# A change to a kernel

A Trainium2 kernel in raw Bass. Each change is traced through the code before it is run; then its result is given, and at the end why.

## The inputs

From the reference program:

~~~python
D_MODEL = 1024
BATCH = 1
SEQ = 512
DEPTH = 2
DEC_BATCH = 1
DEC_SEQ = 256
PAST_LEN = 128
GRID_W = 64
HEAD_DIM = 64
ROPE_THETA = 10000.0
NORM_EPS = 1e-6
Q_BLOCK = 128
A_Q_HEADS = 4
A_KV_HEADS = 2
CONV_CH = 256
CONV_WIDTH = 31
C_Q_HEADS = 4
C_KV_HEADS = 2
WINDOW = 128
GLA_HEADS = 4
GLA_DK = 64
GLA_DV = 64
GLA_RANK = 16
GLA_TAU = 16.0
GLA_CHUNK = 64
N_BRANCH = 4
BRANCH_W = 256
N_EXPERTS = 16
EXPERT_FF = 1024
EC_CAPACITY = 2
PLE_DIM = 256
A_COLS = (A_Q_HEADS + 2 * A_KV_HEADS) * HEAD_DIM
B_COLS = 2 * CONV_CH
C_COLS = (C_Q_HEADS + 2 * C_KV_HEADS) * HEAD_DIM
D_COLS = GLA_HEADS * (2 * GLA_DK + 2 * GLA_DV) + 2 * GLA_RANK
G_COLS = N_BRANCH * D_MODEL
IN_COLS = A_COLS + B_COLS + C_COLS + D_COLS + G_COLS
kernel_name = 'hybrid_parallel_encoder_ec_moe'
F32 = jnp.float32
~~~

The reference program's inputs, by name, type and shape:

~~~text
x_prompt: float32 [1, 512, 1024]
x_sample: float32 [1, 256, 1024]
p_prompt: float32 [2, 1, 512, 256]
p_sample: float32 [2, 1, 256, 256]
norm_mix: float32 [2, 1024]
w_in: float32 [2, 1024, 6688]
qk_norm: float32 [2, 2, 64]
sink_logit: float32 [2, 4]
conv_dw: float32 [2, 31, 256]
conv_dw_b: float32 [2, 256]
conv_ln_g: float32 [2, 256]
conv_ln_b: float32 [2, 256]
gla_w2: float32 [2, 2, 16, 256]
gla_b2: float32 [2, 2, 256]
gla_norm: float32 [2, 64]
w_branch: float32 [2, 4, 256, 1024]
w_out: float32 [2, 1024, 1024]
norm_ffn: float32 [2, 1024]
w_router: float32 [2, 1024, 16]
w_gate_e: float32 [2, 16, 1024, 1024]
w_up_e: float32 [2, 16, 1024, 1024]
w_down_e: float32 [2, 16, 1024, 1024]
norm_ple: float32 [2, 1024]
w_ple_gate: float32 [2, 1024, 1024]
w_ple_proj: float32 [2, 256, 1024]
norm_final: float32 [1024]
~~~

## The kernel

This version passes the check below. Parts that the changes do not touch are left out, as marked.

~~~python
from contextlib import ExitStack
import concourse.bass as bass
from concourse import mybir
import numpy as np
F32 = mybir.dt.float32
F32R = mybir.dt.float32r
I32 = mybir.dt.int32
U32 = mybir.dt.uint32
ALU = mybir.AluOpType
ACT = mybir.ActivationFunctionType
AX = mybir.AxisListType
DEPTH, D, SEQ, DEC = 2, 1024, 512, 256
TOK = SEQ + DEC
NT = TOK // 128
GROUPS = [(0, SEQ // 128), (SEQ // 128, NT)]
TILE_GROUP = [GROUPS[0]] * (SEQ // 128) + [GROUPS[1]] * (DEC // 128)
KT = D // 128
HD = 64
EPS = 1e-6
UC = 2592
IN_COLS = UC + 4 * D
# ... lines 22 to 24 left out
NE, CAPP, CAPS = 16, 2 * SEQ // 16, 2 * DEC // 16
CAP = CAPP + CAPS
# ... lines 27 to 37 left out
S_P = S_E + ES * NE
# ... lines 39 to 41 left out
LAND = [(R_E[j] + ES * NE // RING + (j < 8)) * 16 for j in range(RING)]
RAW, SPLIT = 8, 4
NF, FRAW, FSPLIT = NB * D // 128, 3, 2
F_ROPE, F_Z, F_ATT, F_CONV, F_GLA, F_SCAN, F_GLB, F_TAIL = 0, 5, 7, 16, 18, 24, 25, 31
NTAP = 8
F_UNITS = [n for n in range(48) if n >= 16 or n % 4 == 0]
T_N0, T_G, T_P, T_N1 = 0, 12, 24, 30
# ... lines 49 to 55 stand in the diff
AD_P, ADPL = 12, 24
K_ID = 0
K_WM = 128
K_CUM = K_WM + 384
K_IND = K_CUM + 6 * 128
K_GM = K_IND + 2
# ... lines 62 to 69 stand in the diff
    c[:, K_WM + 256:K_WM + 384] = np.where(i[None, :] <= i[:, None], 0, -1e30)
    same = (i[:, None] // 64) == (i[None, :] // 64)
    j, q = i[:, None], i[None, :]
# ... lines 73 to 77 left out
    for n, m in enumerate(mats):
        c[:, K_CUM + n * 128:K_CUM + (n + 1) * 128] = np.asarray(m, np.float32) / 16
# ... lines 80 to 85 left out
    def tables(pos, dim):
        inv = np.float32(10000.0) ** (-np.arange(0, dim, 2, dtype=np.float32) / np.float32(dim))
        a = pos.astype(np.float32)[:, None] * inv[None, :]
        return np.cos(a), np.sin(a)
    s = np.arange(SEQ)
# ... lines 91 to 93 left out
    ca = np.concatenate([rc, rc, cc, cc], 1)
    sa = np.concatenate([-rs, rs, -cs, cs], 1)
    cp = np.concatenate([tc, tc], 1)
    sp = np.concatenate([-ts, ts], 1)
# ... lines 98 to 100 left out
def build(nc, x_p, x_s, p_p, p_s, norm_mix, w_in, qk_norm, sink, conv_w, conv_b, ln_g, ln_b, gla_w2, gla_b2,
          gla_norm, w_branch, w_out, norm_ffn, w_router, w_gate, w_up, w_down, norm_ple, w_pg, w_pp,
          norm_final, consts, y_p, y_s):
    ctx = ExitStack()
    with ctx:
        def sb(name, shape, dt=F32):
            return ctx.enter_context(nc.sbuf_tensor(name, shape, dt))
        def sem(name):
            return ctx.enter_context(nc.semaphore(name))
        x_d = nc.dram_tensor("x_res", [TOK, D], F32).ap()
        g_d = nc.dram_tensor("gate_logits", [NF, 128, TOK], F32).ap()
        h2_d = nc.dram_tensor("h2_rows", [TOK, D], F32).ap()
        cst = sb("cst", [128, K_N])
# ... lines 114 to 122 left out
        wr = sb("wr", [128, KT, NE])
# ... lines 124 to 141 left out
        M0 = U0 + (NT * UC * 4 + 31) // 32 * 32
        MIX = 45568
        END = M0 + MIX + TOK * 4
        fence = sb("fence", [128, (END - base) // 4])
        assert nc.sbuf_base <= nc.sbuf_usable_end
        def at(name, shape, off, dt=F32):
            return nc.alloc_sbuf_tensor_at(name, shape, dt, offset=off)
        raw = [at(f"raw{i}", [128, 1024], R0 + i * 4096) for i in range(RAW)]
        raw += [at(f"raw{RAW + i}", [128, 1024], H0 + i * 4096) for i in range(RING - RAW)]
        hT = [at(f"hT{n}", [128, KT, TOK], H0 + n * KT * TOK * 4, F32R) for n in range(2)]
        merged = at("merged", [128, KT, TOK], H0 + KT * TOK * 4)
        u = at("u", [128, NT, UC], U0)
        rows = at("rows", [128, NT, D], U0)
        gain = at("gain", [128, D], U0 + NT * D * 4)
        pp = at("pp", [128, NT, D], U0 + (NT * D + D) * 4)
        xnb = at("xnb", [128, 2, D], U0 + (2 * NT * D + D) * 4)
        prow = at("prow", [128, NT, PLE], U0 + (2 * NT * D + D) * 4)
        h2b = pp
        h2t = [raw[4 + n][:].rearrange("p (k n) -> p k n", n=128) for n in range(4)]
        gsig = at("gsig", [128, NT, 512], M0 + 4 * 8192)
        whi = [at(f"whi{n}", [128, 1024], M0 + n * 4096, F32R) for n in range(SPLIT)]
        wlo = [at(f"wlo{n}", [128, 1024], M0 + (SPLIT + n) * 4096, F32R) for n in range(SPLIT)]
        oT = [at(f"oT{n}", [128, 2, TOK], M0 + 4 * 8192 + n * 2 * TOK * 4, F32R) for n in range(2)]
        ur = at("ur", [128, NT, UC], U0, F32R)
        ublk = u[:, :, 0:2048].rearrange("p t (b h n) -> p t b h n", h=2, n=256)
        urblk = ur[:, :, 0:2048].rearrange("p t (b h n) -> p t b h n", h=2, n=256)
        gates0 = at("gates0", [128, NB, NT, 128], M0 + 4 * 8192)
        gates = (gates0, u[:, :, 2048:2560].rearrange("p t (i n) -> p i t n", n=128))
        fhi = [at(f"fhi{n}", [128, KT, 128], R0 + (4 + 2 * n) * 4096, F32R) for n in range(FSPLIT)]
        flo = [at(f"flo{n}", [128, KT, 128], R0 + (5 + 2 * n) * 4096, F32R) for n in range(FSPLIT)]
        fout = [raw[3][:, 0:TOK], at("fout1", [128, TOK], M0 + MIX)[:]]
        e_at = [H0 + 4 * 4096, H0 + 2 * KT * TOK * 4]
        def moe(name, shape, dt=F32):
            n = 4
            for v in shape[1:]:
                n *= v
            off = e_at[0]
            e_at[0] = (off + n + 31) // 32 * 32
            assert e_at[0] <= e_at[1]
            return at(name, shape, off, dt)
        xe = moe("xe", [CAP, D])
        xeT = [moe(f"xeT{n}", [128, KT, CAP], F32R) for n in range(2)]
# ... lines 184 to 189 stand in the diff
        lsm = moe("lsm", [128, NT])
        scores = moe("scores", [64 + NE, DEC])
        upper = moe("upper", [NE, 2, CAPP])
# ... lines 193 to 200 stand in the diff
        top = moe("top", [64 + NE, CAPP])
        topi = moe("topi", [64 + NE, CAPP], U32)
        m_at = [M0]
        def mix(name, shape, dt=F32):
# ... lines 205 to 209 left out
            assert m_at[0] <= M0 + MIX, name
            return at(name, shape, off, dt)
# ... lines 212 to 251 left out
        m_at[0] = M0
        la = at("la", [128, NT, 512], M0 + 4 * 8192)
# ... lines 254 to 258 left out
        BOTH = m_at[0] - M0
# ... lines 260 to 262 left out
        w3 = at("w3", [98, 512], M0 + BOTH, F32R)
        assert m_at[0] <= M0 + 4 * 8192
        PS = ctx.enter_context(nc.psum_tensor("PS", [128, 8, 512], F32))
# ... lines 266 to 271 left out
        s_xin = [sem(f"s_xin{i}") for i in range(NT)]
# ... lines 273 to 282 left out
        s_thi = sem("s_thi")
        s_tlo = sem("s_tlo")
        s_acc = sem("s_acc")
        s_ea = sem("s_ea")
# ... lines 287 to 339 left out
        s_ga = sem("s_ga")
        s_sil = sem("s_sil")
        s_hid = sem("s_hid")
# ... lines 343 to 349 stand in the diff
        w_out_f = w_out.rearrange("l k n -> (l k) n")
        wg_f = w_gate.rearrange("l e k n -> (l e k) n")
        wu_f = w_up.rearrange("l e k n -> (l e k) n")
# ... lines 353 to 364 left out
        def branch_bank(k):
            kind, m = T_UNITS[k]
            return PS[:, (4, 3, 5)[m] if kind == "D" else 3, :].rearrange("p (k n) -> p k n", n=256)
# ... lines 368 to 377 left out
        P_DVE, P_ACT = 3, 9
        def pp_bank(n):
            return (1, 4, 5)[n % 3]
# ... lines 381 to 387 stand in the diff
            return {F_Z + 1: 2, F_CONV + 1: 4}.get(f, 6)
        def gate_evicted(l, f):
# ... lines 390 to 392 left out
        def wait_alone(eng, sem_, value):
            value = eng.to_reg(value)
            eng.wait_ge(s_cst, 16)
            eng.wait_ge(sem_, value)
        def accumulated(eng, chunks, step_, t):
            if t < NT - 1:
                eng.wait_ge(s_acc, chunks * (NT - 1) + (t + 1))
            else:
                eng.wait_ge(s_used, step_ + (1 + SPLIT))
        @block.sync
        def _(sp):
            def fetch(j, src, r0, nk, c0, n):
                sp.dma_start(cols(raw[j], nk, n),
                             src[bass.ds(r0, nk * 128), :][:, bass.ds(c0, n)].rearrange("(k p) n -> p k n", p=128)
# ... lines 407 to 410 left out
            def load_x(t, l=0):
                src = x_d[t * 128:(t + 1) * 128, :]
                if l == 0:
                    src = x_p[0, t * 128:(t + 1) * 128, :] if t < 4 else x_s[0, (t - 4) * 128:(t - 3) * 128, :]
                sp.dma_start(rows[:, t, :], src).then_inc(s_xin[t], 16)
            load_x(0)
            sp.dma_start(gain[:], norm_mix[0:1, :].broadcast_to([128, D])).then_inc(s_id, 16)
            sp.dma_start(cst[:, 0:128], consts[:, 0:128]).then_inc(s_id, 16)
            for l in range(DEPTH):
                for ck in range(NCH):
                    for j in range(4):
                        load(l * SPL + ck * 4 + j, ck % 2 * 4 + j, w_in_f, l * D + j * 256, 2, ck * CW, CW)
                        if l == 0 and ck == 0 and j == 0:
                            load_x(1)
                    if l == 0 and ck == 0:
                        for t in range(2, NT):
                            load_x(t)
                        sp.dma_start(cst[:, 128:K_N], consts[:, 128:K_N]).then_inc(s_cst, 16)
                def load_gate(f):
# ... lines 430 to 433 left out
                    sp.dma_start(raw[f % FRAW][:].rearrange("p (k n) -> p k n", n=128),
                                 w_in_f[bass.ds(l * D, D), UC + f % NB * D + f // NB * 128:UC + f % NB * D + f // NB * 128 + 128]
                                 .rearrange("(k p) n -> p k n", p=128)).then_inc(s_fraw[f % FRAW], 16)
                def load_branch(g):
                    sp.wait_ge(s_lo, l * SPL + (S_G + g + 1))
                    sp.dma_start(raw[g][:].rearrange("p (k n) -> p k n", n=128),
                                 w_br_f[bass.ds(l * (NB * 256), NB * 256), g * 128:(g + 1) * 128]
# ... lines 441 to 469 left out
                for g in range(2, 10):
                    if g < 8:
                        load_gates(g)
                    if g >= 2:
                        j = g - 2
                        load(l * SPL + (S_O + j), j, w_out_f, l * D + (j % 4) * 256, 2, (j // 4) * 512, 512)
# ... lines 476 to 480 left out
                for n, (src, t0, nt) in enumerate(((p_p, 0, 4), (p_s, 4, 2))):
                    sp.dma_start(prow[:, t0:t0 + nt, :],
                                 src.rearrange("l a s d -> (l a s) d")[bass.ds(l * (nt * 128), nt * 128), :]
                                 .rearrange("(t p) d -> p t d", p=128)).then_inc(s_pin, 16)
# ... lines 485 to 488 left out
                def expert(e, s):
                    if s < 16:
                        fetch(s % RING, (wg_f, wu_f)[s // 4 % 2], l * (NE * D) + e * D + s % 4 * 256, 2, s // 8 * 512, 512)
                    else:
                        j = s - 16
                        fetch(s % RING, wd_f, l * (NE * FF) + e * FF + (j // 4 * 512 + j % 2 * 256), 2, j // 2 % 2 * 512, 512)
# ... lines 495 to 504 left out
                store_row(NT - 1)
                for s in range(1, 4):
# ... lines 507 to 515 stand in the diff
                with sp.Fori(0, NE - 1) as e:
# ... lines 517 to 528 stand in the diff
                sp.dma_start(dst, rows[:, t, :]).then_inc(s_yo, 16)
            sp.wait_ge(s_yo, 16 * NT)
        @block.gpsimd
        def _(pool):
            def wait(s, value):
                if isinstance(value, int):
                    pool.wait_ge(s, value)
                else:
                    wait_alone(pool, s, value)
            def load_gain(row):
                pool.dma_start(gain[:], row.broadcast_to([128, D])).then_inc(s_gain, 16)
            def store_x(ed):
                for t in range(NT):
                    wait(s_ed, ed + (t + 1))
                    pool.dma_start(x_d[t * 128:(t + 1) * 128, :], rows[:, t, :]).then_inc(s_xst[t], 16)
            def stored(n):
                for t in range(NT):
                    wait(s_xst[t], n * 16)
# ... lines 547 to 551 left out
            for l in range(DEPTH):
                wait(s_ea, l * AAPL + 6 + 6)
                for k in range(2):
                    src = qk_norm.rearrange("l k d -> l (k d)")[bass.ds(l, 1), k * HD:(k + 1) * HD]
                    for h in ((0, 1, 2, 3) if k == 0 else (4, 5)):
                        pool.dma_start(gqk[:, h, :], src.broadcast_to([128, HD])).then_inc(s_small, 16)
                pool.dma_start(sink_b[:], sink[bass.ds(l, 1), :].broadcast_to([128, 4])).then_inc(s_small, 16)
                pool.dma_start(cw[:], conv_w.rearrange("l c w -> (l c) w")[bass.ds(l * 256, 256), :]
                               .rearrange("(h p) w -> p h w", p=128)).then_inc(s_small, 16)
                pool.dma_start(cb[:], conv_b.rearrange("l (c o) -> (l c) o", o=1)[bass.ds(l * 256, 256), :]
                               .rearrange("(h p) o -> p (h o)", p=128), allow_slow_non_contiguous=True).then_inc(s_small, 16)
                pool.dma_start(lng[:], ln_g[bass.ds(l, 1), :].broadcast_to([128, 256])).then_inc(s_small, 16)
                pool.dma_start(lnb[:], ln_b[bass.ds(l, 1), :].broadcast_to([128, 256])).then_inc(s_small, 16)
                pool.dma_start(gng[:], gla_norm[bass.ds(l, 1), :].broadcast_to([128, HD])).then_inc(s_small, 16)
                for k in range(3):
                    for n in range(2):
                        pool.dma_start(w2b[32 * k + 16 * n:32 * k + 16 * n + 16, 256 * n:256 * n + 256],
                                       gla_w2.rearrange("l n r c -> (l n r) c")[bass.ds(l * 32 + n * 16, 16), :]
                                       ).then_inc(s_small, 16)
                pool.dma_start(w2b[96:98, :], gla_b2.rearrange("l n c -> l (n c)")[bass.ds(l, 1), :]
                               .broadcast_to([2, 512])).then_inc(s_small, 16)
                pool.dma_start(wr[:], w_router.rearrange("l k n -> (l k) n")[bass.ds(l * D, D), :]
                               .rearrange("(k p) n -> p k n", p=128)).then_inc(s_small, 16)
                NSM = 20 * 16
                wait(s_small, l * NSM + NSM)
                wait(s_cst, 16)
                nc.gpsimd.tensor_scalar(gqk[:, 4:6, :], gqk[:, 4:6, :], 8.0, None, ALU.mult)
                nc.gpsimd.tensor_scalar(gng[:], gng[:], 8.0, None, ALU.mult).then_inc(s_smallx, 1)
                wait(s_ea, l * AAPL + 36 + 6)
                for t in range(NT):
# ... lines 582 to 593 left out
                    if t >= 2:
                        wait(s_tC, l * NT + t - 1)
                    nc.gpsimd.tensor_tensor(rC[:, t % 2], twice(c1), twice(c2), ALU.add)
                    pool.drain().then_inc(s_rC, 1)
                wait(s_tA, l * NT + NT)
                wait(s_tC, l * NT + NT)
                nc.gpsimd.memset(zT[:], 0.0).then_inc(s_zpad, 1)
                wait(s_ob, l * NT + NT)
# ... lines 602 to 605 left out
                for g in range(8):
                    G = gates[g % 2]
                    wait(s_gm[0], l * 8 + g + 1)
                    wait(s_gm[1], l * 8 + g + 1)
                    nc.gpsimd.tensor_tensor(G[:, 0], G[:, 0], G[:, 1], ALU.add).then_inc(s_ga1, 1)
                    pool.drain()
                    wait(s_gm[2], l * 8 + g + 1)
                    nc.gpsimd.tensor_tensor(G[:, 0], G[:, 0], G[:, 2], ALU.add).then_inc(s_ga2, 1)
                    pool.drain()
                    wait(s_gm[3], l * 8 + g + 1)
                    nc.gpsimd.tensor_tensor(merged[:, g, :].rearrange("p (t n) -> p t n", n=128), G[:, 0], G[:, 3],
                                            ALU.add).then_inc(s_mg, 1)
                wait(s_mg, l * 8 + 8)
                wait(s_used, l * SPL + (S_O + SPLIT))
                load_gain(norm_ffn[bass.ds(l, 1), :])
                store_x(l * ADPL + 6 + 6)
                wait(s_xn, l * 18 + 12)
                load_gain(norm_ple[bass.ds(l, 1), :])
                nc.gpsimd.memset(scores[:], -1.0).then_inc(s_scz, 1)
                stored(l * 2 + 1)
                for t in range(NT):
                    wait(s_h2[t], l * 16 + 16)
# ... lines 628 to 646 stand in the diff
                    store_x(l * ADPL + AD_P + 6 + 6)
                else:
                    load_gain(norm_final.rearrange("(a d) -> a d", a=1))
        @block.scalar
        def _(act):
            A = nc.scalar.activation
            act.drain().then_inc(s_thi, 2)
            act.drain().then_inc(s_ea, 6)
# ... lines 655 to 674 left out
            def mean_square(t):
                A(xnb[:, t % 2, :], rows[:, t, :], ACT.Square, scale=1.0 / 32, accum_out=ms[:, t:t + 1])
# ... lines 677 to 695 left out
            def u_out(l, ck, t):
# ... lines 697 to 707 left out
                A(u[:, t, ck * CW:(ck + 1) * CW], PS[:, t, 0:CW], ACT.Copy).then_inc(s_ea, 1)
            warm(ACT.Sqrt)
            for t in range(2):
                act.wait_ge(s_xin[t], 16)
# ... lines 712 to 718 left out
            for t in range(2, 3):
                act.wait_ge(s_xin[t], 16)
                norm_square(0, T_N0, t)
                root(t)
            act.wait_ge(s_xin[3], 16)
            norm_square(0, T_N0, 3)
            root(3)
            for l in range(DEPTH):
                norm_hi(l, T_N0, 2)
                if l == 0:
                    act.wait_ge(s_xin[4], 16)
# ... lines 730 to 732 left out
                if l == 0:
                    act.wait_ge(s_xin[5], 16)
# ... lines 735 to 922 left out
                def p_out(n):
                    p_done(act, l, n)
                    act.wait_ge(s_h2[n % 6], l * 16 + 16)
                    A(pp[:, n % 6, n // 6 * 512:n // 6 * 512 + 512], PS[:, pp_bank(n), :], ACT.Copy).then_inc(s_pp1, 1)
# ... lines 927 to 931 left out
                    p_out(n)
                for c in range(2):
# ... lines 934 to 940 stand in the diff
                        if s in (3, 11):
                            c = s // 8
                            act.wait_ge(s_used, done)
                            A(sil[:, c * 512:(c + 1) * 512], PS[0:CAP, c, :], ACT.Silu).then_inc(s_sil, 1)
                        if s == 11:
# ... lines 946 to 966 stand in the diff
                    norm_hi(l, T_N2, t)
                    if t + 2 < NT:
                        act.wait_ge(s_xin[t + 2], (2 * l + 3) * 16)
                        norm_square(l, T_N2, t + 2)
                        root(t + 2)
                def gate(c, t):
# ... lines 973 to 975 left out
                    A(gsig[:, t, :], PS[:, t, :], ACT.Sigmoid).then_inc(s_ea, 1)
# ... lines 977 to 986 left out
                last = l == DEPTH - 1
                def squared(t):
                    act.wait_ge(s_ed, l * ADPL + (AD_P + 6 + t + 1 + 6))
                    if last:
# ... lines 991 to 998 left out
                if last:
# ... lines 1000 to 1019 left out
        def _(dve):
            V = nc.vector
            dve.drain().then_inc(s_lo, RAW)
            dve.drain().then_inc(s_tlo, 2)
# ... lines 1024 to 1032 left out
            def t_lo(j, dst, src, hi_part):
                dve.wait_ge(s_thi, j + 1 + 2)
                V.tensor_tensor(dst, src, hi_part.bitcast(F32), ALU.subtract).then_inc(s_tlo, 1)
# ... lines 1036 to 1073 left out
            for l in range(DEPTH):
# ... lines 1075 to 1079 left out
                for ck in range(NCH):
                    for n in range(4 if ck else 0):
                        lo(l * SPL + ck * 4 + n, (ck % 2) * 4 + n, 2 * CW)
                    if ck == 1:
                        dve.wait_ge(s_ea, l * AAPL + 6 + 6)
# ... lines 1085 to 1100 left out
                dve.wait_ge(s_ea, l * AAPL + 36 + 6)
# ... lines 1102 to 1145 left out
                def tap(n):
                    k, c = n // 2, n % 2
                    z = zT[:, c, k:k + AW]
                    if k == 0:
                        V.tensor_scalar(zacc[:, c, :], z, cw[:, c, 0:1], cb[:, c:c + 1], ALU.mult,
                                        ALU.add).then_inc(s_conv, 1)
                    else:
                        dve.wait_ge(s_conv, l * (2 * CONVW) + n - 1)
                        V.scalar_tensor_tensor(zacc[:, c, :], z, cw[:, c, k:k + 1], zacc[:, c, :], ALU.mult,
                                               ALU.add).then_inc(s_conv, 1)
                for k in range(NTAP):
                    tap(k)
                for n in range(51):
                    if n < 48:
# ... lines 1160 to 1164 left out
                        else:
# ... lines 1166 to 1172 left out
                            if h == 3:
                                dve.drain()
                                V.tensor_tensor(sk[:, 4 * t:4 * t + 4], nm[:, n - 3:n + 1], sink_b[:],
                                                ALU.add).then_inc(s_sk, 1)
# ... lines 1177 to 1214 left out
                for t in range(NT):
# ... lines 1216 to 1222 left out
                    V.tensor_tensor(zn[:, t % 2, :], zn[:, t % 2, :], lnb[:], ALU.add).then_inc(s_zn, 1)
# ... lines 1224 to 1292 left out
                for n in range(NT + 1):
# ... lines 1294 to 1321 left out
                    if n >= 1:
                        V.tensor_tensor(osq[:], u[:, m, QD:QD + 256], u[:, m, QD:QD + 256], ALU.mult)
                        dve.drain()
                        V.tensor_reduce(oss[:, m, :], heads(osq[:]), AX.X, ALU.add)
# ... lines 1326 to 1355 left out
                def out_evac(c, t):
                    accumulated(dve, l * CPL + (C_O + c), l * SPL + (S_O + 4 * c + 3), t)
                    if c == 0:
                        dve.wait_ge(s_xin[t], (2 * l + 2) * 16)
                    r = rows[:, t, c * 512:(c + 1) * 512]
                    V.tensor_tensor(r, r, PS[:, t, :], ALU.add).then_inc(s_ed, 1)
                def o_lo(j):
                    lo(l * SPL + (S_O + j), j, 1024 if j < 8 else 512)
# ... lines 1364 to 1370 stand in the diff
                p_lo(l, 1)
                o_lo(6)
                p_lo(l, 2)
# ... lines 1374 to 1387 left out
                for n in range(P_DVE):
                    p_out(n)
                dve.wait_ge(s_rt, l * NT + NT)
                pr = PS[:, 0, 0:NT * NE].rearrange("p (t e) -> p t e", e=NE)
                V.tensor_reduce(lmx[:], pr, AX.X, ALU.max)
                dve.drain()
                V.tensor_tensor(lg[:], pr, bc(lmx[:], NE), ALU.subtract).then_inc(s_lm, 1)
                dve.wait_ge(s_le, l + 1)
                V.tensor_reduce(lsm[:], lg[:], AX.X, ALU.add)
# ... lines 1397 to 1399 left out
                V.tensor_tensor(lg[:], lg[:], bc(lmx[:], NE), ALU.mult).then_inc(s_af, 1)
                dve.wait_ge(s_aft, l + 1)
                dve.wait_ge(s_scz, l + 1)
                for h in range(2):
                    V.tensor_copy(scores[32 * h:32 * h + NE, :], PS[0:NE, 3, h * DEC:(h + 1) * DEC])
                V.tensor_copy(scores[64:64 + NE, :], PS[0:NE, 2, 0:DEC])
# ... lines 1406 to 1414 left out
                V.tensor_copy(upper[:, 1, :], top[32:32 + NE, ::-1])
                V.tensor_scalar(upper[:, 0, :], topi[32:32 + NE, ::-1], float(DEC), None, ALU.add)
                V.tensor_copy(lower[:], topi[0:NE, :])
                V.tensor_scalar(pick[:, 0, CAPP:CAP], topi[64:64 + NE, 0:CAPS], float(SEQ), None, ALU.add)
                V.tensor_copy(pick[:, 1, CAPP:CAP], top[64:64 + NE, 0:CAPS])
                dve.drain()
                V.tensor_tensor(first[:], top[0:NE, :], upper[:, 1, :], ALU.is_ge)
                V.tensor_tensor(pick[:, 1, 0:CAPP], top[0:NE, :], upper[:, 1, :], ALU.max)
                V.tensor_copy(pick[:, 0, 0:CAPP], upper[:, 0, :])
                dve.drain()
                V.copy_predicated(pick[:, 0, 0:CAPP], first[:].bitcast(I32), lower[:])
                dve.drain().then_inc(s_pick, 1)
# ... lines 1427 to 1433 stand in the diff
                for c in range(2):
                    k = slice(4 * c, 4 * c + 4)
# ... lines 1436 to 1442 stand in the diff
                            c = s // 8
                            dve.wait_ge(s_used, l * SPL + e * ES + (S_E + s + 1 + SPLIT))
                            dve.wait_ge(s_sil, l * 32 + e * 2 + (c + 1))
                            h = sil[:, c * 512:(c + 1) * 512]
                            V.tensor_tensor(h, h, PS[0:CAP, 2 + c, :], ALU.mult).then_inc(s_hid, 1)
                        if s == 11:
# ... lines 1449 to 1459 stand in the diff
                    norm_lo(l, T_N2, t)
                    if t + 2 < NT:
                        norm_out(l, 2, t + 2)
                def gated(c, t):
                    dve.wait_ge(s_ea, l * AAPL + (AA_P + 6 * c + t + 1 + 6))
                    if 6 * c + t >= P_DVE:
                        dve.wait_ge(s_pp1, l * P_ACT + 6 * c + t - P_DVE + 1)
                    V.tensor_tensor(gsig[:, t, :], gsig[:, t, :], pp[:, t, c * 512:(c + 1) * 512], ALU.mult)
                    dve.drain()
                    r = rows[:, t, c * 512:(c + 1) * 512]
                    V.tensor_tensor(r, r, gsig[:, t, :], ALU.add).then_inc(s_ed, 1)
# ... lines 1471 to 1478 left out
                last = l == DEPTH - 1
                def next_norm(t):
                    if last:
                        normalise(DEPTH * 3, DEPTH * 18, t, rows[:, t, :])
# ... lines 1483 to 1488 left out
                if last:
# ... lines 1490 to 1504 left out
        def _(pe):
# ... lines 1506 to 1508 left out
            def transposes(j, b, blocks, free, np_=128, w=128):
                sm_, v = free
                pe.wait_ge(sm_, v)
                for n, x in enumerate(blocks):
                    m = nc.tensor.transpose(PS[:, 6 + b, n * np_:(n + 1) * np_], x, ident[0:np_, 0:np_])
                m.then_inc(s_tp, 1)
            def norm_t(l, n, j0, t, src, plain=False):
                pe.wait_ge(s_xn, l * 18 + (n * 6 + t + 1))
                for c in range(2):
# ... lines 1518 to 1520 left out
                    else:
                        free = (s_tlo, l * TLL + lo_count(j - 2) + 2)
# ... lines 1523 to 1563 left out
            for l in range(DEPTH):
# ... lines 1565 to 1574 left out
                pe.wait_ge(s_ea, l * AAPL + 36 + 6)
# ... lines 1576 to 1654 left out
                def branch_transposes(k):
                    if k < 9:
                        pe.wait_ge(s_tlo, l * TLL + (T_G + k + 2))
# ... lines 1658 to 1788 left out
                for g in range(8):
                    pe.wait_ge(s_lo, l * SPL + (S_G + g + 1 + RAW))
                    w = [x[g % SPLIT][:].rearrange("p (k n) -> p k n", n=128) for x in (whi, wlo)]
                    for i in range(NB):
                        if g >= 1:
                            pe.wait_ge(s_gm[i], l * 8 + g)
                        elif i < 3:
                            pe.wait_ge(s_tlo, l * TLL + (T_G + (9, 11, 12)[i] + 2))
# ... lines 1797 to 1803 left out
                def p_t(t):
                    transposes(None, t % 2, [prow[:, t, k * 128:(k + 1) * 128] for k in range(2)],
                               (s_tlo, l * TLL + lo_count(T_P + t - 2) + 2))
                def p_product(n):
                    c, t = n // 6, n % 6
                    if n in (0, 6):
                        pe.wait_ge(s_lo, l * SPL + (S_PP + 2 * c + 2 + RAW))
# ... lines 1811 to 1817 stand in the diff
                    for k in range(2):
                        m = product(PS[:, pp_bank(n), :], (oT[0][:, k, s], oT[1][:, k, s]),
                                    (whi[2 * c + k][:, 0:512], wlo[2 * c + k][:, 0:512]), k == 0, k == 1)
# ... lines 1821 to 1827 stand in the diff
                         release)
                def out_tile(t):
                    for j in range(5, 8):
                        out_step(j, [t], t == NT - 1)
                def router(t):
                    pe.wait_ge(s_thi, l * TPL + (T_N1 + 2 * t + 2 + 2))
                    for k in range(KT):
                        mm = nc.tensor.matmul(PS[:, 0, t * NE:(t + 1) * NE], h2t[t % 4][:, k, :],
# ... lines 1836 to 1838 left out
                    norm_t(l, 1, T_N1, t, h2b[:, t, :], True)
                for j in range(5):
                    if j < 4:
# ... lines 1842 to 1848 stand in the diff
                        p_t(j)
                p_t(5)
                out_tile(0)
# ... lines 1852 to 1857 left out
                pe.wait_ge(s_tlo, l * TLL + lo_count(T_P + 5) + 2)
# ... lines 1859 to 1866 left out
                for t in range(NT):
                    b, o = (3, t) if t < 4 else (2, t - 4)
                    mm = nc.tensor.transpose(PS[0:NE, b, o * 128:(o + 1) * 128], lg[:, t, :], ident)
# ... lines 1870 to 1872 left out
                wait_alone(pe, s_pick, l + 1)
                for n in range(2):
                    mm = nc.tensor.transpose(PS[0:CAP, 0, n * NE:(n + 1) * NE], pick[:, n, :], ident[0:NE, 0:NE])
# ... lines 1876 to 1882 stand in the diff
                               (s_thi, l * TPL + (T_E + c - 1 + 2)), CAP)
                def expert_steps(e, s0, n, bank, x, k0, first, last):
                    for j in range(n):
                        pe.wait_ge(s_lo, l * SPL + e * ES + (S_E + s0 + j + 1 + RAW))
                        w = [cols(x_[(s0 + j) % SPLIT], 2, 512) for x_ in (whi, wlo)]
                        for k in range(2):
                            kk = k0 + 2 * j + k
                            m = product(PS[0:CAP, bank, :], (x[0][:, kk, :], x[1][:, kk, :]), (w[0][:, k, :], w[1][:, k, :]),
# ... lines 1891 to 1897 stand in the diff
                        expert_steps(e, 8 * c, 4, c, xeT, 0, True, True)
                        if c == 1:
                            pe.wait_ge(s_hid, l * 32 + e * 2 + 1)
                            transposes(None, 0, [sil[:, k * 128:(k + 1) * 128] for k in range(4)], (s_tlo, tl), CAP)
                        expert_steps(e, 8 * c + 4, 4, 2 + c, xeT, 0, True, True)
                    pe.wait_ge(s_tlo, tl + 1)
                    expert_steps(e, 16, 2, 4, hidT, 0, True, False)
# ... lines 1905 to 1918 stand in the diff
                    pe.wait_ge(*normed(l, T_N2, t))
                    chunk(l * SPL + S_P, 512, g_free(0), [t], t == NT - 1)
                    if t + 2 < NT:
                        norm_t(l, 2, T_N2, t + 2, xnb[:, t % 2, :])
# ... lines 1923 to 1939 left out
def kernel(**inputs):
# ... lines 1941 to 1944 left out
    for name in _NAMES:
        a = np.asarray(inputs[name])
        if name == "conv_dw":
            a = a.transpose(0, 2, 1)
        arrays[f"in_{name}"] = np.ascontiguousarray(a)
# ... lines 1950 to 1952 left out
    for n, s in (("out_prompt", SEQ), ("out_sample", DEC)):
        args.append(nc.dram_tensor(n, [1, s, D], F32, kind="ExternalOutput").ap())
# ... lines 1955 to 1957 left out
~~~

## The check

Each version is built for the chip and then run in the instruction-level simulator with its race detector on. The run must end, and the outputs must be finite and agree with the reference within bounds. A version can fail by a data race, a semaphore race, a deadlock, NaN or inf, wrong values, a read of memory that it has not written, or a refusal by the build. The simulator fills memory that was never written with NaN and refuses most reads of bytes that still belong to an earlier tile.

## Change 1, to the kernel above

~~~diff
--- before.py
+++ after.py
@@ -49,7 +49,7 @@
 T_UNITS = [("AB", 0), ("AB", 1), ("C", 0), ("AB", 2), ("AB", 3), ("C", 1), ("AB", 4), ("AB", 5), ("C", 2),
            ("D", 0), ("D", 1), ("D", 2)]
 T_E = T_N1 + 12
-T_N2 = T_E + 4 * NE + 2
+T_N2 = T_E + 4 * NE
 TPL = T_N2 + 12
 C_O, C_P, CPL = 6, 8, 10
 AA_P, AAPL = 36, 48
@@ -62,8 +62,12 @@
 K_RA = K_GM + 512
 K_RC = K_RA + 2 * 4 * HD
 K_N = K_RC + 2 * 4 * HD
+NBK = 2
+K_TOK = K_N
+K_ALL = K_TOK + NBK * 128
 def shape_constants():
-    c = np.zeros((128, K_N), np.float32)
+    c = np.zeros((128, K_ALL), np.float32)
+    c[:, K_TOK:K_ALL] = np.arange(NBK * 128)
     i = np.arange(128)
     c[:, K_ID:K_ID + 128] = np.eye(128)
     c[:, K_WM:K_WM + 128] = np.where(i[None, :] >= i[:, None], 0, -1e30)
@@ -184,6 +188,8 @@
         sil = moe("sil", [CAP, FF])
         hidT = [moe(f"hidT{n}", [128, KT, CAP], F32R) for n in range(2)]
         ye = moe("ye", [CAP, D])
+        token = moe("token", [CAP, NBK * 128])
+        hot = moe("hot", [CAP, NBK * 128])
         e_at[:] = [M0 + 4 * 8192 + NT * 512 * 4, END]
         lg = moe("lg", [128, NT, NE])
         lmx = moe("lmx", [128, NT])
@@ -193,8 +199,9 @@
         lower = moe("lower", [NE, CAPP])
         first = moe("first", [NE, CAPP])
         pick = moe("pick", [NE, 2, CAP])
-        idxT = moe("idxT", [CAP, NE + 1], U32)
+        idxT = moe("idxT", [CAP, NE], U32)
         gateT = moe("gateT", [CAP, NE])
+        idx_l = moe("idx_l", [CAP, 1])
         idx_g = moe("idx_g", [CAP, 1], U32)
         idx_s = moe("idx_s", [CAP, 1], U32)
         e_at[:] = [U0 + (2 * NT * D + 3 * D) * 4, M0]
@@ -343,7 +350,7 @@
         s_y = sem("s_y")
         s_sca = sem("s_sca")
         s_pin = sem("s_pin")
-        s_ppm, s_pp0, s_pp1 = sem("s_ppm"), sem("s_pp0"), sem("s_pp1")
+        s_unit, s_taken, s_pp1 = sem("s_unit"), sem("s_taken"), sem("s_pp1")
         s_yo = sem("s_yo")
         w_in_f = w_in.rearrange("l k n -> (l k) n")
         w_br_f = w_branch.rearrange("l b k n -> (l b k) n")
@@ -381,7 +388,7 @@
         def p_done(eng, l, n):
             c, t = n // 6, n % 6
             if t < NT - 1:
-                eng.wait_ge(s_ppm, (2 * l + c) * (NT - 1) + t + 1)
+                eng.wait_ge(s_unit, l * (2 * (NT - 1) + 2 * NBK) + c * (NT - 1) + t + 1)
             else:
                 eng.wait_ge(s_used, l * SPL + S_PP + 2 * c + 2 + SPLIT)
         def gate_bank(f):
@@ -507,9 +514,10 @@
                     sp.wait_ge(s_lo, l * SPL + (S_PP + s + 1 + RAW))
                     expert(0, s)
                 sp.wait_ge(s_rt, l * NT + NT)
+                sp.dma_start(token[:], consts[0:CAP, K_TOK:K_ALL]).then_inc(s_pin, 16)
                 for s in range(4, RAW):
                     expert(0, s)
-                sp.wait_ge(s_ga, l * (17 * 16) + 16)
+                sp.wait_ge(s_ga, l * (16 * 16) + 16)
                 for s in range(RING, ES):
                     sp.wait_ge(s_lo, l * SPL + (S_E + s - RING + 1 + RAW))
                     expert(0, s)
@@ -517,12 +525,21 @@
                     for s in range(ES):
                         sp.wait_ge(s_lo, l * SPL + e * ES + (S_E + ES + s - RING + 1 + RAW))
                         expert(e + 1, s)
-                for j in range(8):
+                def load_pg(j):
                     sp.wait_ge(s_lo, l * SPL + (S_P + j - RING + 1 + RAW))
                     fetch(j, wpg_f, l * D + j % 4 * 256, 2, j // 4 * 512, 512)
+                def reload(t):
+                    sp.dma_start(rows[:, t, :], x_d[t * 128:(t + 1) * 128, :]).then_inc(s_xin[t], 16)
+                for j in range(4):
+                    load_pg(j)
+                sp.wait_ge(s_sca, l * 256 + 240)
+                for t in range(NBK):
+                    reload(t)
+                for j in range(4, 8):
+                    load_pg(j)
                 sp.wait_ge(s_sca, l * 256 + 256)
-                for t in range(NT):
-                    sp.dma_start(rows[:, t, :], x_d[t * 128:(t + 1) * 128, :]).then_inc(s_xin[t], 16)
+                for t in range(NBK, NT):
+                    reload(t)
             for t in range(NT):
                 sp.wait_ge(s_xn, DEPTH * 18 + t + 1)
                 dst = y_p[0, t * 128:(t + 1) * 128, :] if t < 4 else y_s[0, (t - 4) * 128:(t - 3) * 128, :]
@@ -628,19 +645,27 @@
                 wait(s_idx, l + 1)
                 pool.indirect_dma_start(out=xe[:], out_offset=None, in_=h2_d,
                                         in_offset=bass.IndirectOffsetOnAxis(ap=idxT[:, 0:1], axis=0)).then_inc(s_ga, 16)
-                with pool.Fori(0, NE) as e:
+                def add_rows(e):
+                    wait(s_y, l * 32 + e * 2 + 2)
+                    pool.indirect_dma_start(out=x_d, out_offset=bass.IndirectOffsetOnAxis(ap=idx_s[:, 0:1], axis=0),
+                                            in_=ye[:], in_offset=None, compute_op=ALU.add).then_inc(s_sca, 16)
+                with pool.Fori(0, NE - 1) as e:
                     nc.gpsimd.tensor_copy(idx_s[:], idxT[:, bass.ds(e, 1)])
                     wait(s_tp, l * TPL + e * 4 + (T_E + 2))
-                    wait(s_ga, l * (17 * 16) + e * 16 + 16)
+                    wait(s_ga, l * (16 * 16) + e * 16 + 16)
                     nc.gpsimd.tensor_copy(idx_g[:], idxT[:, bass.ds(e + 1, 1)])
                     pool.drain()
                     pool.indirect_dma_start(out=xe[:], out_offset=None, in_=h2_d,
                                             in_offset=bass.IndirectOffsetOnAxis(ap=idx_g[:, 0:1], axis=0)
                                             ).then_inc(s_ga, 16)
-                    wait(s_y, l * 32 + e * 2 + 2)
-                    pool.indirect_dma_start(out=x_d, out_offset=bass.IndirectOffsetOnAxis(ap=idx_s[:, 0:1], axis=0),
-                                            in_=ye[:], in_offset=None, compute_op=ALU.add).then_inc(s_sca, 16)
+                    add_rows(e)
                     wait(s_sca, l * 256 + e * 16 + 16)
+                nc.gpsimd.tensor_copy(idx_s[:], idxT[:, NE - 1:NE])
+                pool.drain()
+                for t in range(NBK):
+                    wait(s_xin[t], (2 * l + 3) * 16)
+                add_rows(NE - 1)
+                wait(s_sca, l * 256 + 256)
                 wait(s_xn, l * 18 + 18)
                 if l < DEPTH - 1:
                     load_gain(norm_mix[l + 1:l + 2, :])
@@ -934,7 +959,7 @@
                     t_hi(l * TPL + (T_E + c), xeT[0][:, 4 * c:4 * c + 4, :], tbank(c, 4, CAP))
                 e_hi(2)
                 e_hi(3)
-                with act.Fori(0, NE) as e:
+                def expert_act(e, last):
                     for s in range(ES):
                         done = l * SPL + e * ES + (S_E + s + 1 + SPLIT)
                         j = l * TPL + e * 4 + (T_E + 2)
@@ -946,21 +971,26 @@
                             t_hi(j, hidT[0][:, 0:4, :], tbank(0, 4, CAP))
                         if s == 17:
                             t_hi(j + 1, hidT[0][:, 4:8, :], tbank(1, 4, CAP))
-                        if s == 19:
+                        if s == 19 and not last:
                             t_hi(j + 2, xeT[0][:, 0:4, :], tbank(0, 4, CAP))
-                        if s == 21:
+                        if s == 21 and not last:
                             t_hi(j + 3, xeT[0][:, 4:8, :], tbank(1, 4, CAP))
                         if s in (21, 23):
                             c = (s - 21) // 2
+                            if last:
+                                act.wait_ge(s_sca, l * 256 + 240)
                             wait_alone(act, s_used, done)
                             A(ye[:, c * 512:(c + 1) * 512], PS[0:CAP, 4 + c, :], ACT.Copy,
-                              scale=gateT[:, bass.ds(e, 1)]).then_inc(s_y, 1)
+                              scale=gateT[:, NE - 1:NE] if last else gateT[:, bass.ds(e, 1)]).then_inc(s_y, 1)
                         n = (s + 4) % RING
                         hi_part(l * SPL + e * ES + (S_E + s + 4), n, 1024,
                                 l * LAND[n] + e * 32 + (R_E[n] * 16 + 16 + (s + 4) // RING * 16))
+                with act.Fori(0, NE - 1) as e:
+                    expert_act(e, False)
+                expert_act(NE - 1, True)
                 warm(ACT.Sqrt)
-                for t in range(2):
-                    act.wait_ge(s_xin[t], (2 * l + 3) * 16)
+                for t in range(NBK):
+                    act.wait_ge(s_taken, l * (P_DVE + NBK) + P_DVE + t + 1)
                     norm_square(l, T_N2, t)
                     root(t)
                 for t in range(NT):
@@ -1364,7 +1394,7 @@
                 def p_out(n):
                     p_done(dve, l, n)
                     dve.wait_ge(s_h2[n], l * 16 + 16)
-                    V.tensor_copy(pp[:, n, 0:512], PS[:, pp_bank(n), :]).then_inc(s_pp0, 1)
+                    V.tensor_copy(pp[:, n, 0:512], PS[:, pp_bank(n), :]).then_inc(s_taken, 1)
                 o_lo(4)
                 o_lo(5)
                 p_lo(l, 0)
@@ -1427,7 +1457,7 @@
                 dve.wait_ge(s_pickt, l + 1)
                 V.tensor_copy(idxT[:, 0:NE], PS[0:CAP, 0, 0:NE])
                 dve.drain().then_inc(s_idx, 1)
-                V.tensor_copy(idxT[:, NE:NE + 1], PS[0:CAP, 0, 0:1])
+                V.tensor_copy(idx_l[:], PS[0:CAP, 0, NE - 1:NE])
                 V.tensor_copy(gateT[:], PS[0:CAP, 0, NE:2 * NE])
                 for n in range(2):
                     lo(l * SPL + (S_E + n), n, 1024, RING)
@@ -1436,7 +1466,14 @@
                     t_lo(l * TPL + (T_E + c), xeT[1][:, k, :], tbank(c, 4, CAP), xeT[0][:, k, :])
                 for n in range(2, 4):
                     lo(l * SPL + (S_E + n), n, 1024, RING)
-                with dve.Fori(0, NE) as e:
+                def add_back(t):
+                    dve.wait_ge(s_xin[t], (2 * l + 3) * 16)
+                    for c in range(2):
+                        dve.wait_ge(s_unit, l * (2 * (NT - 1) + 2 * NBK) + 2 * (NT - 1) + 2 * t + c + 1)
+                        r = rows[:, t, c * 512:(c + 1) * 512]
+                        m = V.tensor_tensor(r, r, PS[:, 2 * t + c, :], ALU.add)
+                    m.then_inc(s_taken, 1)
+                def expert_dve(e, last):
                     for s in range(ES):
                         j = l * TPL + e * 4 + (T_E + 2)
                         if s in (7, 15):
@@ -1449,11 +1486,21 @@
                             t_lo(j, hidT[1][:, 0:4, :], tbank(0, 4, CAP), hidT[0][:, 0:4, :])
                         if s == 17:
                             t_lo(j + 1, hidT[1][:, 4:8, :], tbank(1, 4, CAP), hidT[0][:, 4:8, :])
-                        if s == 19:
+                        if s == 19 and not last:
                             t_lo(j + 2, xeT[1][:, 0:4, :], tbank(0, 4, CAP), xeT[0][:, 0:4, :])
-                        if s == 21:
+                        if s == 12 and last:
+                            dve.wait_ge(s_pin, l * 48 + 48)
+                            V.tensor_scalar(hot[:], token[:], idx_l[:, 0:1], None, ALU.is_equal)
+                        if s == 21 and not last:
                             t_lo(j + 3, xeT[1][:, 4:8, :], tbank(1, 4, CAP), xeT[0][:, 4:8, :])
+                        if s == 23 and last:
+                            add_back(0)
                         lo(l * SPL + e * ES + (S_E + s + 4), s + 4, 1024, RING)
+                with dve.Fori(0, NE - 1) as e:
+                    expert_dve(e, False)
+                expert_dve(NE - 1, True)
+                for t in range(1, NBK):
+                    add_back(t)
                 norm_out(l, 2, 0)
                 norm_out(l, 2, 1)
                 for t in range(NT):
@@ -1811,7 +1858,7 @@
                     if n < 3:
                         pe.wait_ge(s_ed, l * ADPL + (6 + pp_bank(n) + 1 + 6))
                     elif n < 3 + P_DVE:
-                        pe.wait_ge(s_pp0, l * P_DVE + n - 3 + 1)
+                        pe.wait_ge(s_taken, l * (P_DVE + NBK) + n - 3 + 1)
                     else:
                         pe.wait_ge(s_pp1, l * P_ACT + n - 3 - P_DVE + 1)
                     s = slice(t * 128, (t + 1) * 128)
@@ -1821,7 +1868,7 @@
                         if t == NT - 1:
                             m.then_inc(s_used, 1)
                     if t < NT - 1:
-                        m.then_inc(s_ppm, 1)
+                        m.then_inc(s_unit, 1)
                 def out_step(j, tiles, release):
                     step(l * SPL + (S_O + j), j % 4, 512, 2 * (j % 4), tiles, j % 4 == 0, j % 4 == 3,
                          (lambda t: (s_gm[t // 2], l * 8 + 8)) if j < 4 else (lambda t: (s_ed, l * ADPL + (t + 1 + 6))),
@@ -1842,7 +1889,7 @@
                         pe.wait_ge(s_ml, l * 8 + (2 * j + 2))
                     out_step(j, range(NT), True)
                     if j == 1:
-                        pe.wait_ge(s_pin, l * 32 + 32)
+                        pe.wait_ge(s_pin, l * 48 + 32)
                         pe.wait_ge(s_gm[3], l * 8 + 8)
                         p_t(0)
                     if j >= 1:
@@ -1876,7 +1923,7 @@
                 mm.then_inc(s_pickt, 1)
                 for n in range(8, 12):
                     p_product(n)
-                pe.wait_ge(s_ga, l * (17 * 16) + 16)
+                pe.wait_ge(s_ga, l * (16 * 16) + 16)
                 pe.wait_ge(s_idx, l + 1)
                 for c in range(2):
                     transposes(None, c, [xe[:, k * 128:(k + 1) * 128] for k in range(4 * c, 4 * c + 4)],
@@ -1891,7 +1938,7 @@
                                         first and j == 0 and k == 0, last and j == n - 1 and k == 1)
                         m.then_inc(s_used, 1)
                 pe.wait_ge(s_pp1, l * P_ACT + P_ACT)
-                with pe.Fori(0, NE) as e:
+                def expert_pe(e, last):
                     tl = l * TLL + e * 4 + (T_E - 12 + 2 + 2)
                     pe.wait_ge(s_tlo, tl)
                     for c in range(2):
@@ -1905,14 +1952,28 @@
                     pe.wait_ge(s_hid, l * 32 + e * 2 + 2)
                     transposes(None, 1, [sil[:, k * 128:(k + 1) * 128] for k in range(4, 8)], (s_tlo, tl), CAP)
                     expert_steps(e, 18, 2, 5, hidT, 0, True, False)
-                    pe.wait_ge(s_ga, l * (17 * 16) + e * 16 + 32)
-                    transposes(None, 0, [xe[:, k * 128:(k + 1) * 128] for k in range(4)], (s_tlo, tl + 1), CAP)
+                    if not last:
+                        pe.wait_ge(s_ga, l * (16 * 16) + e * 16 + 32)
+                        transposes(None, 0, [xe[:, k * 128:(k + 1) * 128] for k in range(4)], (s_tlo, tl + 1), CAP)
                     pe.wait_ge(s_tlo, tl + 2)
                     expert_steps(e, 20, 2, 4, hidT, 4, False, True)
-                    transposes(None, 1, [xe[:, k * 128:(k + 1) * 128] for k in range(4, 8)], (s_tlo, tl + 2), CAP)
+                    if not last:
+                        transposes(None, 1, [xe[:, k * 128:(k + 1) * 128] for k in range(4, 8)], (s_tlo, tl + 2), CAP)
                     expert_steps(e, 22, 2, 5, hidT, 4, False, True)
+                with pe.Fori(0, NE - 1) as e:
+                    expert_pe(e, False)
+                expert_pe(NE - 1, True)
+                def back(t, c):
+                    pe.wait_ge(s_y, l * 32 + 30 + c + 1)
+                    nc.tensor.matmul(PS[:, 2 * t + c, :], hot[:, t * 128:(t + 1) * 128], ye[:, c * 512:(c + 1) * 512],
+                                     start=True, stop=True).then_inc(s_unit, 1)
+                for t in range(NBK):
+                    for c in range(2):
+                        back(t, c)
                 def g_free(c):
-                    return lambda t: (s_ea, l * AAPL + (AA_P + 6 * (c - 1) + t + 1 + 6))
+                    if c == 0:
+                        return lambda t: (s_taken, l * (P_DVE + NBK) + P_DVE + min(t // 2 + 1, NBK))
+                    return lambda t: (s_ea, l * AAPL + (AA_P + t + 1 + 6))
                 for t in range(2):
                     norm_t(l, 2, T_N2, t, xnb[:, t, :])
                 for t in range(NT):
~~~

### Trace

1. Hunks in order.
- `T_N2` loses 2, and `TPL` follows.
- `NBK`, `K_TOK`, `K_ALL`: the constants gain 256 columns holding 0..255.
- `token`, `hot` [96,256] join the pool after `ye`. `idxT` loses a column; `idx_l` [96,1] is new.
- `s_unit` and `s_taken` replace `s_ppm` and `s_pp0`; `p_done` uses 14 per layer.
- SP: `token` load on `s_pin`, `s_ga` stride 256, row tiles 0 and 1 reloaded at `s_sca` 240, the others at 256.
- Pool: loop of 15 experts, then a last scatter behind `s_xin[0..1]`.
- ACT: last expert peeled, with a `s_sca` 240 wait before `ye`; norms of tiles 0 and 1 wait on `s_taken`.
- DVE: `idx_l`, `hot`, `add_back` on banks 0..3, last expert peeled.
- PE: `s_taken`, `s_unit`, `s_pin` and `s_ga` constants; last expert peeled; four `back` matmuls into banks 0..3; `g_free(0)` changed.

2. Transpose count. The layer has 2 `xe` units, then 15 experts of 4, then 2 for expert 15: 64 = `4 * NE`. Expert 15's `hidT` units are T_E+62 and T_E+63, just below T_N2. `e*4 + T_E+2` for e=0, 7, 14 gives T_E+2, +30, +58, so the pool's wait still means that the current `xe` has been transposed.

3. `s_ga`. One initial gather plus 15 in the loop is 16*16 per layer. PE waits up to e=14: 14*16+32 = 256. The pool's wait at e=14 is 240. All are reachable, and the layer-1 base is 256.

4. `s_pin`. Can the token load's increments satisfy the PE wait for `l*48+32`? The load is issued after `s_rt` reaches NT. Router 5 needs all of `out_tile(5)`, which PE issues after its `s_pin` wait at j==1. DVE waits for 48 before layer 1 can issue more. No mixing of increments.

5. Are all new counts reachable? `s_unit` gets 10 from `p_product` and 4 from `back`, so `add_back` waits for 11..14. `s_taken` gets 3+2; ACT waits for 4 and 5. `s_y` for expert 15 reaches 31 and 32, matching `30 + c + 1`. In layer 1 the bases are 14, 5 and 32. These agree.

6. Deadlock at `if s == 23 and last: add_back(0)`? It needs `back(0,1)`, hence `s_y` 32, hence expert step 23. DVE split the weights of step 23 at s=19, since each trip handles s+4. It also needs `s_xin[0]`. SP's `load_pg(0..3)` waits for expert steps 12..15 to be split, done at s=8..11, then for `s_sca` 240, which needs only scatter 14. ACT's `hi_part` for S_P+3 needs `load_pg(3)`, already issued. There is no cycle.

7. Operands of `back`. `hot` slice [96,128] is stationary, `ye` [96,512] is moving, and the output is one bank of 512 fp32 with start set. Both are fp32 in SBUF, so this is legal. `token`, `idx_l` and `hot` are fp32, and the equality is exact on integers up to 767. Tokens above 255 match nothing, so columns 0..255 receive exactly expert 15's rows. `hot` is written at DVE s==12, before the `t_lo` at s==17 that PE awaits through `tl + 2`; `token` is behind `s_pin` 48.

8. Banks. Banks 0 and 1 were read by Silu, banks 2 and 3 by the DVE multiply. PE waits for `s_hid` e*2+2, and the multiply itself waits for `s_sil`. The next chunk's banks 0,1 wait for taken+1 and banks 2..5 for taken+2. Banks 4 and 5 were read by the `ye` copies, for which PE waited at `s_y` 32. No conflict.

9. DRAM side. The reload of tiles 0 and 1 reads `x_d` after scatter 14. Scatter 15 is issued after both `s_xin` values, so it cannot touch those bytes during the read. Tiles 2..5 load after 256. The one-hot product supplies the missing addend for 0 and 1. Values agree.

10. Space, relative to H0. The pool starts at 16384. `xe` ends at 20480, the `xeT` pair at 26624, `sil` at 30720, the `hidT` pair at 36864, `ye` at 40960, `token` at 41984, `hot` at 43008. The limit is 49152. It fits, but `hT[1]` occupies 24576..49152 and therefore covers `ye`, `token` and `hot`. `token` lands in k=5 and k=6 of `merged`, whose last readers are the out-projection steps, finished by router 5 (step 4).

11. `ye` has two readers after `s_y` 32: the PE `back` matmuls and the scatter DMA `in_=ye[:]`. When is `ye` overwritten? The T_N2 normalisation refills the transposed operand. Tile 0 of `hT[1]` covers bytes 24576 + k*3072 up to +512. For k=4 that is 36864..37376, and for k=5 it is 39936..40448. Both lie inside `ye` at 36864..40960. Against `back` this is ordered, because PE transposes tile 0 after the four matmuls and the Trainium skill's TensorE page says that matmuls complete in program order.

12. Against the scatter? In the passing code every row tile, 0 included, was loaded after `s_sca` 256, so the whole normalisation followed the last read of `ye`. Now the chain for tile 0 is: `s_sca` 240, reload, `s_xin[0]`, `add_back(0)`, `s_taken`, `norm_square`, `root`, `norm_out(l, 2, 0)`, `norm_t`, `norm_hi(l, T_N2, 0)`, `norm_lo(l, T_N2, 0)`. No member waits for 256. The first dependence on 256 is `s_xin[t + 2]` with t=0, awaited by ACT after `norm_hi` of tile 0; DVE's `norm_out(l, 2, t + 2)` also follows `norm_lo` of tile 0.

13. Does the scatter's own issue help? The pool issues it after `s_y` 32 and the two `s_xin`, and its only completion signal is `s_sca` 256. DVE waits for `s_y` through `s_unit`, which says nothing of the DMA. The skill's DMA page states that landing is known only from the full completion count. The read of `ye` is thus unordered with the DVE write in both layers. The body of `norm_lo` is left out; that its low parts go to `hT[1]` is inferred from the hi/lo pairing of `hT` and the T_N2 chunk that consumes it.

14. `ye` before expert 15 writes it: the new `s_sca` 240 wait covers scatter 14. Earlier experts are covered by the gather that follows the pool's `s_sca` wait, which PE awaits before step 20. `idx_s` is rewritten only after scatter 14. These are sound.

15. Weighing: counts, banks, values and space close. The early start of tiles 0 and 1 removes the only edge between the last scatter's read of `ye` and the refill of `hT[1]`. The edge is absent on every schedule, and the race detector should report it in layer 0. The forecast is a data race on `ye`; the doubt is the unseen destination of `norm_lo`.

Verdict before the run: it fails with a data race (chance of passing: 13 in 100).

### Result

The version failed with a data race.

~~~text
RaceCondition: Single-core race (core 0)
WRITE(hT1_62) without proper synchronization with prior op READ(ye_94) that updates s_sca to 256, but this WRITE only waited on s_sca >= 240. The prior op is SDMA packets on SWDGE queue 0 (qPoolDynamic) engines 0,1,2,3,4,5,6,7,8,9,10,11,12,13,14,15 (#59 on engine 0).
Prior Instruction I-1442 :  PL DMACopy out=[dt.float32@x_res_set:[[1024, 768], [1, 1024]]] in=[dt.float32@ye_94_set:[[1024, 96], [1, 1024]], dt.uint32@idx_s_109_set:[[1, 96], [1, 1]], R[Pool_last_index_1440]] queue=qPoolDynamic mode=Copy oob_is_err=True cce_op=AluOpType.add single_packet=False ant_dge_precooked=False  update:S[s_sca]+=16
Current Instruction I-6422 : DVE TensorTensor wait:S[s_thi]>=110 out=[dt.float32r@hT1_62_set+3072:[[6144, 128], [768, 4], [1, 128]]] in=[dt.float32@PS_set+3584:[[4096, 128], [1, 512]], dt.float32@hT0_61_set+3072:[[6144, 128], [768, 4], [1, 128]]] op=AluOpType.subtract  update:S[s_tlo]++1
~~~

## Trying a fix

Steps 12 and 13 found it: I-6422 is DVE's `norm_lo` for tile 0, k=4..7, writing `hT1_62` over `ye_94` while I-1442, scatter 15, may still read. Only 240 was awaited, through `s_xin[0]`; DVE needs `s_sca` 256 before its first `norm_lo`.

~~~diff
--- before.py
+++ after.py
@@ -1504,4 +1504,5 @@
                 norm_out(l, 2, 0)
                 norm_out(l, 2, 1)
+                dve.wait_ge(s_sca, l * 256 + 256)
                 for t in range(NT):
                     norm_lo(l, T_N2, t)
~~~

The wait precedes every T_N2 write into `hT[1]` and keeps the early reload, `add_back` and norms of tiles 0 and 1. Scatter 15 needs only `s_y` 32 and `s_xin[0..1]`, so no cycle forms. Layer 1's increments follow the pool's own wait for 256, so the count is clean. The `hot` reads end before PE's tile 0 transposes. A second fault hidden later, in the chunk banks or layer 1, remains the doubt. Chance of passing: 84 in 100.

The patched version passed the check.

The passing run confirms that a DVE wait for the full count ends the race, and it showed no second fault; the patched version was not run on a chip. The wait cures the fault and keeps the early reload, `add_back` and norms. It gives up overlap of the last scatter with tile 0's low parts, those of k=0..3 included, which lie outside `ye`. That the wait precedes every T_N2 write into `hT[1]` rests on the bodies of `norm_out`, `norm_hi` and `norm_lo`, which are left out. The forecast's "needs only" is false: before scatter 15 the pool also waits for `s_sca` 240.

## Why change 1 failed

The deciding rule is from the Trainium skill's DMA page: only the full completion count tells a waiting engine that all of a DMA's data has landed, and so that its reads of the source are over. In the kernel before the change every row tile was reloaded after `s_sca` 256, which protected the same overlap of `ye` and `hT[1]`. A chip could be harmed too: a late source read would add normalised low parts to `x_res`. That is not run.

The trace in hindsight. The forecast was right. Step 12 decided it, on the overlap computed in step 11, and step 13 holds.

Step 10 is false where it says "`token` lands in k=5 and k=6 of `merged`". `token` is 40960..41984 and k=5 spans 39936..43008, so `token` and `hot` both lie in k=5 alone. The ordering argument there is unaffected.

Step 13 inferred that `norm_lo` writes `hT[1]`; the message's `out` operand settles that. Its "in both layers" is reported only for layer 0. Step 4 rests on left-out lines for the router order.

To carry over. When a reload is moved ahead of the last completion count of a DMA, list every buffer that DMA still reads or writes and every tensor aliased to those bytes, then check that each later write to what it reads, and each later read or write of what it writes, is ordered after it by some other path; for a compute engine a wait for the full count starts such a path.
